# A change to a kernel

A Trainium2 kernel in raw Bass. Each change is traced through the code before it is run; then its result is given, and at the end why.

## The inputs

From the reference program:

~~~python
D_MODEL = 1024
BATCH = 1
SEQ = 128
DEPTH = 1
DEC_BATCH = 1
DEC_SEQ = 512
PAST_LEN = 128
GRID_W = 64
N_HEADS = 8
QK_NOPE = 64
QK_ROPE = 32
V_HEAD = 64
Q_LORA = 256
KV_LORA = 128
ROPE_AXIS = QK_ROPE // 2
ROPE_BASE = 10000.0
ATTN_SCALE = (QK_NOPE + QK_ROPE) ** -0.5
Q_BLOCK = 128
D_CONV = D_MODEL
CONV_W = 3
N_GROUPS = 4
EXP_PER_GROUP = 8
N_EXPERTS = N_GROUPS * EXP_PER_GROUP
TOP_K = 2
D_EXPERT = 256
EPS = 1e-6
IN_COLS = 3 * D_CONV + Q_LORA + KV_LORA + QK_ROPE + 2 * D_MODEL
kernel_name = "hybrid_dit_conv_mla_hmoe_step"
_drawn_inputs = setup_inputs
def setup_inputs(seed: int = 0) -> dict:
    key = jax.random.key(seed)
    ks = jax.random.split(key, 32)
    f32 = jnp.float32
    def nrm(k, shape, scale):
        return jax.random.normal(k, shape, f32) * scale
    def gain(k, shape):
        return 1.0 + 0.05 * jax.random.normal(k, shape, f32)
    L = DEPTH
    return {
        'x_prompt': nrm(ks[0], (BATCH, SEQ, D_MODEL), 1.0),
        'x_sample': nrm(ks[1], (DEC_BATCH, DEC_SEQ, D_MODEL), 1.0),
        'cache_ckv': nrm(ks[2], (DEC_BATCH, DEPTH, PAST_LEN, KV_LORA), 1.0),
        'cache_krope': nrm(ks[3], (DEC_BATCH, DEPTH, PAST_LEN, QK_ROPE), 1.0),
        'c': nrm(ks[4], (DEC_BATCH, D_MODEL), 1.0),
        'c_ctx': nrm(ks[5], (D_MODEL,), 1.0),
        'norm1': gain(ks[6], (L, D_MODEL)),
        'w_ada': nrm(ks[7], (L, D_MODEL, 6 * D_MODEL), D_MODEL ** -0.5),
        'b_ada': nrm(ks[8], (L, 6 * D_MODEL), 0.02),
        'w_in': nrm(ks[9], (L, D_MODEL, IN_COLS), D_MODEL ** -0.5),
        'conv_w': nrm(ks[10], (L, CONV_W, D_CONV), CONV_W ** -0.5),
        'w_conv_out': nrm(ks[11], (L, D_CONV, D_MODEL), D_CONV ** -0.5),
        'q_norm': gain(ks[12], (L, Q_LORA)),
        'w_uq': nrm(ks[13], (L, Q_LORA, N_HEADS * (QK_NOPE + QK_ROPE)), Q_LORA ** -0.5),
        'kv_norm': gain(ks[14], (L, KV_LORA)),
        'w_ukv': nrm(ks[15], (L, KV_LORA, N_HEADS * (QK_NOPE + V_HEAD)), KV_LORA ** -0.5),
        'w_o': nrm(ks[16], (L, N_HEADS * V_HEAD, D_MODEL), (N_HEADS * V_HEAD) ** -0.5),
        'w_mix_out': nrm(ks[17], (L, D_MODEL, D_MODEL), D_MODEL ** -0.5),
        'norm2': gain(ks[18], (L, D_MODEL)),
        'w_grp': nrm(ks[19], (L, D_MODEL, N_GROUPS), D_MODEL ** -0.5),
        'w_exp': nrm(ks[20], (L, D_MODEL, N_EXPERTS), D_MODEL ** -0.5),
        'w_up': nrm(ks[21], (L, N_EXPERTS, D_MODEL, D_EXPERT), D_MODEL ** -0.5),
        'w_gate': nrm(ks[22], (L, N_EXPERTS, D_MODEL, D_EXPERT), D_MODEL ** -0.5),
        'w_down': nrm(ks[23], (L, N_EXPERTS, D_EXPERT, D_MODEL), D_EXPERT ** -0.5),
        'final_norm': gain(ks[24], (D_MODEL,)),
    }
def setup_inputs(seed=0):
    import zlib
    import numpy as np
    out = dict(_drawn_inputs(seed))
    spreads = {}
    factors = {'cache_ckv': 3.464, 'cache_krope': 5.759, 'q_norm': 8.0}
    for name, (base, spread) in spreads.items():
        noise = np.random.default_rng([zlib.crc32(name.encode()), seed]).standard_normal(out[name].shape)
        drawn = base * np.exp(spread * noise) if base else spread * noise
        out[name] = __import__('jax').numpy.asarray(drawn.astype(out[name].dtype))
    for name, factor in factors.items():
        out[name] = (out[name] * factor).astype(out[name].dtype)
    return out
~~~

## The kernel

This version passes the check below. Parts that the changes do not touch are left out, as marked.

~~~python
from contextlib import ExitStack
import numpy as np
import concourse.bass as bass
from concourse import mybir
ALU = mybir.AluOpType
ACT = mybir.ActivationFunctionType
AXX = mybir.AxisListType.X
F32 = mybir.dt.float32
F32R = mybir.dt.float32r
BF16 = mybir.dt.bfloat16
U32 = mybir.dt.uint32
I32 = mybir.dt.int32
P = 128
D = 1024
KD = D // P
N_SAMPLE, N_PROMPT, N_PAST = 512, 128, 128
T = N_SAMPLE + N_PROMPT
NT = T // P
NTS = N_SAMPLE // P
HALF = T // 2
NH, NOPE, ROPE, VH = 8, 64, 32, 64
QK = NOPE + ROPE
QL, KVL = 256, 128
LAT = QL + KVL + ROPE
# ... lines 25 to 33 left out
PIECE = 2048
C_BG, C_CG, C_U, C_LAT = 0, D, 2 * D, 3 * D
C_GC = C_LAT + LAT
C_GM = C_GC + D
# ... lines 38 to 45 left out
HD = D // 2
# ... lines 47 to 78 left out
def build(nc, io):
    es = ExitStack()
    def sem(name):
        return es.enter_context(nc.semaphore(name))
    placed = []
    def sb(name, shape, dt=F32, scope=None):
        placed.append(int(np.prod(shape[1:])) * (2 if dt == BF16 else 4))
        return (scope or es).enter_context(nc.sbuf_tensor(name, shape, dt))
    H2D = nc.dram_tensor("h2_rows", [T, D], F32, kind="Internal").ap()
    YD = nc.dram_tensor("expert_rows", [2 * T, D], F32, kind="Internal").ap()
    GMD = nc.dram_tensor("gate_rows", [P, KD, T], F32, kind="Internal").ap()
    MODW = nc.dram_tensor("mod_rows", [4, P, D // 4], F32, kind="Internal").ap()
# ... lines 91 to 102 left out
    tri_b = sb("tri_b", [P, P], BF16)
    one_b = sb("one_b", [P, P], BF16)
    mixer = ExitStack()
    raw = [sb(f"raw{i}", [P, PIECE], scope=mixer) for i in range(4)]
    rings = ExitStack()
    ada_b = [sb(f"ada_b{i}", [P, 2, D], scope=rings) for i in range(4)]
    rings.close()
    hi = [sb(f"hi{i}", [P, PIECE], F32R, scope=mixer) for i in range(2)]
    lo = [sb(f"lo{i}", [P, PIECE], F32R, scope=mixer) for i in range(2)]
    hT = [sb("hT0", [P, KD, T], F32R, scope=mixer)]
    over_h = ExitStack()
    sgm = sb("sgm", [P, KD, T], scope=over_h)
    over_h.close()
    hT.append(sb("hT1", [P, KD, T], F32R, scope=mixer))
    RINGS = 8 * PIECE * 4 + 2 * KD * T * 4
    part0 = ExitStack()
    x_tok = sb("x_tok", [P, NT, D], scope=part0)
# ... lines 120 to 126 stand in the diff
    cqT = [sb(f"cqT{i}", [P, 2, T], F32R, scope=part1) for i in range(2)]
# ... lines 128 to 133 stand in the diff
    prob = [sb(f"prob{i}", [P, KEYS], scope=part2) for i in range(2)]
    pT = sb("pT", [P, NKT, N_SAMPLE], scope=part2)
    pT_p = sb("pT_p", [P, P], scope=part2)
# ... lines 137 to 144 stand in the diff
    cond = sb("cond", [P, KD, 32], scope=part2)
    bias = sb("bias", [24, D // 4], scope=part2)
    mod = [sb(f"mod{i}", [P, D // 4], scope=part2) for i in range(2)]
    part2.close()
    part3 = ExitStack()
    cT = [sb(f"cT{i}", [P, KD, T], F32R, scope=part3) for i in range(2)]
    merged = sb("merged", [P, KD, T], scope=part3)
    part3c = ExitStack()
    cg_s = [sb(f"cg_s{i}", [P, T], scope=part3c) for i in range(2)]
    u = [sb(f"u{i}", [P, T + 4], scope=part3c) for i in range(2)]
    cv = [sb(f"cv{i}", [P, T + 2], scope=part3c) for i in range(2)]
    part3c.close()
    sg = [sb(f"sg{i}", [P, T], scope=part3) for i in range(2)]
    part3.close()
    mixer.close()
    p6 = ExitStack()
    p6_first = len(placed)
    gain2 = sb("gain2", [P, 2, D], scope=p6)
    shift2 = sb("shift2", [P, 2, D], scope=p6)
    h2s = [sb(f"h2s{i}", [P, D], scope=p6) for i in range(2)]
    norm2_b = sb("norm2_b", [P, D], scope=p6)
# ... lines 166 to 196 left out
    dn_late = sb("w_dn2", [P, 2, D])
    spare = sb("spare", [P, (RINGS - sum(placed) + 31) // 32 * 8])
    assert sum(placed) >= RINGS
    x1 = sb("x1", [P, NT, D])
    gate1 = sb("gate1", [P, 2, D])
    sq2 = sb("sq2", [P, D])
    p7 = ExitStack()
    w_ug = [sb(f"w_ug{i}", [P, 2, 2, 4, DE], scope=p7) for i in range(2)] + ug_late
    early = ExitStack()
    h2T = sb("h2T", [P, KD, T], scope=early)
    early.close()
    w_dn = [sb(f"w_dn{i}", [P, 2, D], scope=p7) for i in range(2)]
    w_dn += [dn_late, sb("w_dn3", [P, 2, D], scope=p7)]
    p7.close()
    p8 = ExitStack()
    ya = [sb(f"ya{i}", [P, 2, D], scope=p8) for i in range(NT)]
    yt = [sb(f"yt{i}", [P, D], scope=p8) for i in range(2)]
    fn_b = sb("fn_b", [P, D], scope=p8)
    p8.close()
    pair = [es.enter_context(nc.psum_tensor(f"pair{i}", [P, 1024], F32)) for i in range(4)]
    bank = [pair[i // 2][:, i % 2 * 512:(i % 2 + 1) * 512] for i in range(8)]
    s_cst, s_vec, s_bc, s_cache, s_bias, s_n2, s_fn = (sem(n) for n in (
# ... lines 219 to 225 stand in the diff
    raw_in = [sem(f"raw_in{i}") for i in range(4)]
    hi_done, lo_done, piece_used = sem("hi_done"), sem("lo_done"), sem("piece_used")
    dchain, achain = sem("dve_chain"), sem("act_chain")
    s_ukv_v = sem("w_ukv_v_in")
    s_vT, c_vT, s_zero, s_cond = sem("vT_ps"), sem("vT_sb"), sem("cond_zeroed"), sem("cond_rdy")
    s_rms0, s_xn, s_xT, s_xTe = sem("rms0"), sem("xn"), sem("xT_ps"), sem("xT_sb")
    s_aff, s_hhi, s_hlo = sem("h_affine"), sem("h_hi"), sem("h_lo")
    s_lat, s_rmsl, s_latn, s_lT, s_lTh, s_lTe = (sem(n) for n in (
        "lat_ps", "rms_lat", "lat_norm", "latT_ps", "latT_hi", "latT_sb"))
    s_kr = sem("k_rope_sb")
    s_q, s_qr, s_tq, s_tqe, s_kv, s_kve = (sem(n) for n in (
        "q_ps", "q_roped", "qT_ps", "qT_sb", "kv_ps", "kv_sb"))
    s_sc, s_mx, s_ex, s_pn, s_tp, s_pe, s_pv, s_oh, s_ol = (sem(n) for n in (
        "scores", "neg_max", "exps", "probs", "pT_ps", "pT_sb", "pv", "o_hi", "o_lo"))
    blk_done, blk_free, gc_free = sem("conv_done"), sem("conv_free"), sem("gate_conv_sb")
    yc_done, yc_free = sem("y_conv_ps"), sem("y_conv_merged")
    gm_done, gm_copied, s_sgm, s_sig, ym_done, ym_free = (sem(n) for n in (
# ... lines 243 to 261 left out
    s_tr, s_xgT, s_si, s_act, s_at, s_aT, s_y, s_xg0 = (sem(n) for n in (
        "xgT_ps", "xgT_sb", "silu_gate", "act_rdy", "actT_ps", "actT_sb", "y_scaled",
        "xg_zeroed"))
    gat, sct = ([sem(f"{n}{i}") for i in range(2)] for n in ("gathered", "scattered"))
    ya_in = [sem(f"ya_in{i}") for i in range(NT)]
    s_ysum = sem("expert_rows_added")
    y_out = [sem(f"y_out{i}") for i in range(2)]
    s_x2, s_rms3, s_yt = sem("x2_rdy"), sem("rms3"), sem("yt_rdy")
    def v3(t, k, c):
        return t[:, 0:k * c].rearrange("p (k c) -> p k c", k=k)
    def halves(p):
        return [bank[2 * p + h][:, 0:HALF] for h in range(2)]
    def both(p):
        return pair[p][:, :].rearrange("p (h c) -> p h c", h=2)[:, :, 0:HALF]
    w_in = io["w_in"][0]
    RQ, RKV, R2, R3 = 8, 16, 40, 56
    kcol = [0, 128, 256, 384, 640, 512]
# ... lines 279 to 291 stand in the diff
            gm_turn[units.index(u_)] = len(gm_turn)
    gm_last = {n: g // 4 for n, g in gm_turn.items() if g % 4 == 3}
    def size_of(n):
        return 4 * 256 if N_O <= n < N_MIX else PIECE
# ... lines 296 to 304 stand in the diff
        return j0 * (each // 2) + (each // 2 * (d - d % 2) + each)
    def wait_alone(eng, sem_, value):
        eng.wait_ge(sem_, value)
        if not isinstance(value, int):
            eng.sem_inc(turns[eng])
    def ring(j0, d):
        return d % RING if isinstance(j0, int) else RING - 2 + d % 2
    def ring_dma(j0, d, each):
        if isinstance(j0, int):
            return each * (d // RING + 1)
        before = FIXED // RING + 1
        return j0 * (each // 2) + (each // 2 * (d - d % 2 - FIXED) + each * before)
    def extra_of(eng):
        eng.wait_ge(s_extra, 1)
        return eng.value_load(extra_i[0:1, 0:1], min_val=FIXED - NE + 2, max_val=X_MAX)
    def sp_moe(sp):
        def expert_of(j0, d):
# ... lines 322 to 324 left out
        def mod_row(st, part):
            return MODW[part].rearrange("(g r) c -> r g c", g=4)[st].partition_broadcast(P)
        def quarters(t):
            return t.rearrange("p (g c) -> p g c", g=4)
        def load_ug(j0, d):
# ... lines 330 to 332 left out
            elif d >= RING:
                sp.wait_ge(s_ug, nth(j0, d - RING))
            e = expert_of(j0, d)
            for n, w in enumerate((io["w_up"], io["w_gate"])):
                sp.dma_start(w_ug[r][:, n], w[0][bass.ds(e, 1)].rearrange("a (h p k) c -> p (a h) k c", h=2, p=P)
                             ).then_inc(ug_in[r], 16)
        def load_down(j0, d):
# ... lines 340 to 342 left out
            elif d >= RING:
                sp.wait_ge(s_dn, nth(j0, d - RING))
            e = expert_of(j0, d)
            sp.dma_start(w_dn[r][:, :, :], io["w_down"][0][bass.ds(e, 1)].rearrange("a (f p) c -> p (a f) c", p=P)
# ... lines 347 to 350 left out
        sp.dma_start(norm2_b[:, :], io["norm2"].partition_broadcast(P)).then_inc(s_n2, 16)
# ... lines 352 to 355 left out
        sp.dma_start(wrt[:, :, 0:NG], io["w_grp"][0].rearrange("(k p) c -> p k c", p=P)).then_inc(s_wr, 16)
        sp.dma_start(wrt[:, :, NG:], io["w_exp"][0].rearrange("(k p) c -> p k c", p=P)).then_inc(s_wr, 16)
# ... lines 358 to 360 left out
        sp.wait_ge(piece_used, N_MIX + 4)
        for st in range(2):
            for h in range(2):
                sp.dma_start(gate2[h * SL:(h + 1) * SL, st, :].rearrange("p (g c) -> p g c", g=2),
                             MODW[3].rearrange("(g r) c -> r g c", g=4)[st][2 * h:2 * h + 2].partition_broadcast(SL)
# ... lines 366 to 382 left out
        sp.dma_start(fn_b[:, :], io["final_norm"].partition_broadcast(P)).then_inc(s_fn, 16)
# ... lines 384 to 394 left out
    def store(sp, i):
        sp.wait_ge(s_yt, i + 1)
        dst = io["y_sample"][0, i * P:(i + 1) * P, :] if i < NTS else io["y_prompt"][0]
        sp.dma_start(dst, yt[i % 2][:, :]).then_inc(y_out[i % 2], 16)
    def pool_moe(pool):
# ... lines 400 to 403 left out
        def index(t, which, s_at, j0, d):
            pool.tensor_copy(t[d % 2][:, :], lists[:, which, bass.ds(j0 + d, 1)]).then_inc(s_at, 1)
            wait_alone(pool, s_at, nth(j0, d))
        h2_half = H2D.rearrange("t (h c) -> (t h) c", h=2)
        y_half = YD.rearrange("t (h c) -> (t h) c", h=2)
        def gather(j0, d):
            p = d % 2
            index(at_g, 0, s_atg, j0, d)
# ... lines 412 to 415 left out
        def scatter(j0, d):
            p = d % 2
            index(at_s, 1, s_ats, j0, d)
# ... lines 419 to 551 left out
    def act_moe(act, link):
        for i in range(NT):
            act.wait_ge(s_mixe, NT + i + 1)
            link(act.activation(sq2[:, :], x1[:, i, :], ACT.Square, accum_out=stat[:, R2 + i:R2 + i + 1]))
            act.activation(stat[:, R2 + 8 + i:R2 + 9 + i], stat[:, R2 + i:R2 + i + 1], ACT.Sqrt,
                           scale=1.0 / D, bias=stat[:, 95:96]).then_inc(s_rms2, 1)
# ... lines 558 to 561 left out
        for c in range(2):
            act.wait_ge(s_lg, c + 1)
            cs = slice(0, N_SAMPLE) if c == 0 else slice(N_SAMPLE, T)
            act.copy(lg36[:, cs], bank[6 + c][0:NG + NE, 0:N_SAMPLE if c == 0 else N_PROMPT]).then_inc(s_lge, 1)
# ... lines 566 to 569 left out
        def xg_out(j0, d):
            act.wait_ge(s_tr, nth(j0, d))
            act.copy(xgT[d % 2][:, :, :], v3(bank[d % 2], 4, P)).then_inc(s_xgT, 1)
# ... lines 573 to 588 left out
        for i in range(NT):
            act.wait_ge(s_x2, i + 1)
            link(act.activation(sq2[:, :], x1[:, i, :], ACT.Square, accum_out=stat[:, R3 + i:R3 + i + 1]))
            act.activation(stat[:, R3 + 8 + i:R3 + 9 + i], stat[:, R3 + i:R3 + i + 1], ACT.Sqrt,
                           scale=1.0 / D, bias=stat[:, 95:96]).then_inc(s_rms3, 1)
    def h2T_out(act, i):
        act.wait_ge(s_h2T, i + 1)
        for b in range(2):
            x = act.copy(h2T[:, 4 * b:4 * b + 4, i * P:(i + 1) * P], v3(bank[2 + 2 * (i % 2) + b], 4, P))
        x.then_inc(s_h2Te, 1)
    def dve_moe(dve, link):
# ... lines 600 to 686 left out
        dve.sem_inc(s_rdy)
# ... lines 688 to 744 left out
    @block.sync
    def _(sp):
        sp.dma_start(cst[:, :], io["consts"]).then_inc(s_cst, 16)
        sp.dma_start(vecs[0:8, :], io["c"][0].rearrange("(k p) -> k p", p=P)).then_inc(s_vec, 16)
        sp.dma_start(vecs[8:16, :], io["c_ctx"].rearrange("(k p) -> k p", p=P)).then_inc(s_vec, 16)
        sp.dma_start(vecs[16:24, :], io["norm1"][0].rearrange("(k p) -> k p", p=P)).then_inc(s_vec, 16)
        sp.dma_start(vecs[24:48, :], io["conv_w"][0].rearrange("w (k p) -> (w k) p", p=P)).then_inc(s_vec, 16)
        sp.dma_start(bias[:, :], io["b_ada"][0].rearrange("(r c) -> r c", c=D // 4)).then_inc(s_bias, 16)
        def x_rows(i):
            return io["x_sample"][0, i * P:(i + 1) * P, :] if i < NTS else io["x_prompt"][0]
        for i in range(NT):
            sp.dma_start(x_tok[:, i, :], x_rows(i)).then_inc(x_in[i], 16)
        def load(n, src, k, c, i=0, step=0):
            if n >= 4:
                wait_alone(sp, lo_done, i * step + (n - 3))
            sp.dma_start(v3(raw[n % 4], k, c), src).then_inc(raw_in[n % 4], 16)
        def kpc(ap):
# ... lines 762 to 772 stand in the diff
            sp.dma_start(t[:, :, :], kpc(io["w_ada"][0][kh * 256:(kh + 1) * 256, b * D:(b + 1) * D])
                         ).then_inc(s_in, 16)
        for q in range(N_ADA1):
# ... lines 776 to 792 stand in the diff
                    load(N_GM + p, kpc(w_in[:, C_GM + p * 256:C_GM + (p + 1) * 256]), KD, 256)
        with sp.Fori(0, 4) as it:
            for q, c0 in enumerate((C_CG, C_U, C_BG, C_GC)):
                load(N_CONV + q, kpc(w_in[:, bass.ds(it * 256 + c0, 256)]), KD, 256, it, 4)
        for mp in range(4):
            load(N_G + mp, kpc(io["w_conv_out"][0][:, mp * 256:(mp + 1) * 256]), KD, 256)
        sp.wait_ge(piece_used, N_G)
        for i in range(2):
            sp.wait_ge(gm_w[i], 16 * (N_CHUNK // 2))
        sp.dma_start(sgm[:, :, :], GMD).then_inc(s_sgm, 16)
        for mp in range(4):
            load(N_O + mp, kpc(io["w_o"][0][:, mp * 256:(mp + 1) * 256]), 4, 256)
        for c in range(2):
            for kh in range(2):
                load(N_MIX + 2 * c + kh,
                     kpc(io["w_mix_out"][0][kh * 512:(kh + 1) * 512, c * 512:(c + 1) * 512]), 4, 512)
        sp.wait_ge(s_mlo, POOL_LO)
# ... lines 810 to 812 left out
        for st in range(2):
            sp.dma_start(gate1[:, st, :].rearrange("p (g c) -> p g c", g=4),
                         MODW[0].rearrange("(g r) c -> r g c", g=4)[st].partition_broadcast(P)).then_inc(s_g1, 16)
# ... lines 816 to 819 left out
    def _(pool):
        pool.memset(cond[:, :, :], 0.0).then_inc(s_zero, 1)
        pool.wait_ge(s_latn, NT)
        pool.dma_start(io["new_ckv"][0, 0], lat[:, NT - 1, QL:QL + KVL]).then_inc(s_latw, 16)
        pool.dma_start(io["new_krope"][0, 0], lat[:, NT - 1, QL + KVL:LAT]).then_inc(s_latw, 16)
        for b in range(2, 6):
            pool.wait_ge(s_mod, b + 1)
            pool.dma_start(MODW[b - 2], mod[b % 2][:, :]).then_inc(mod_w[b % 2], 16)
        for g in range(N_CHUNK):
            j, cs = gm_block(g)
            pool.wait_ge(gm_copied, g + 1)
# ... lines 831 to 836 left out
    def _(pe):
# ... lines 838 to 849 left out
        def ada(q, out):
            b, kh = q // 4, q % 4
            t, s_in, v = ada_buf(q)
            group = [out[32 * g:32 * (g + 1), :] for g in range(4)]
            if kh == 0:
                for g in range(4):
                    r = 4 * b + g
                    pe.matmul(group[g], ident[0:24, r:r + 1].to_broadcast([24, 32]), bias[:, :], start=True, stop=False)
            pe.wait_ge(s_in, v)
            for k in range(2):
                for g in range(4):
                    x = pe.matmul(group[g], cond[:, 2 * kh + k, :], t[:, k, g * 256:(g + 1) * 256],
                                  start=False, stop=(kh == 3 and k == 1))
            x.then_inc(ada_used, 1)
# ... lines 864 to 874 left out
        def mod_turn(b):
            pe.wait_ge(s_mod, b + 1)
            for e in range(2):
                x = pe.transpose(bank[5 - b][:, e * P:(e + 1) * P], mod[b][:, e * P:(e + 1) * P], ident)
            x.then_inc(s_modT, 1)
# ... lines 880 to 882 left out
        pe.wait_ge(s_xTe, 3)
        for q in range(N_ADA1):
            ada(q, bank[6 + q // 4][:, 0:256])
            if q == 5:
                mod_turn(0)
        mod_turn(1)
        pe.wait_ge(s_xTe, NT)
        for kh in range(2):
            n = N_LAT + kh
            pe.wait_ge(lo_done, n + 1)
            wv = [v3(t, 4, LAT) for t in (hi[n % 2], lo[n % 2])]
            for k in range(4):
                kk = 4 * kh + k
                pe.wait_ge(s_hlo, kk + 1)
                for i in range(NT):
                    x = prod(bank[i][:, 0:LAT], [t[:, kk, i * P:(i + 1) * P] for t in hT],
                             [t[:, k, :] for t in wv], kk == 0, kk == KD - 1)
# ... lines 900 to 908 stand in the diff
                pe.transpose(b[:, k * P:(k + 1) * P], lat[:, i, k * P:(k + 1) * P], ident)
            pe.transpose(b[:, 256:384], lat[:, i, QL:QL + KVL], ident)
            pe.transpose(b[0:ROPE, 384:512], lat[:, i, QL + KVL:LAT], ident).then_inc(s_lT, 1)
        pe.wait_ge(lo_done, N_UQ + 1)
        wq = [v3(t, 2, NH * QK) for t in (hi[N_UQ % 2], lo[N_UQ % 2])]
        def q_of(i):
            pe.wait_ge(s_lTe, i + 1)
            if i == 1:
                pe.wait_ge(s_kr, 2)
            if i >= 2:
                pe.wait_ge(s_qr, i - 1)
            for c in range(2):
                for k in range(2):
                    x = prod(bank[2 * (i % 2) + c][:, 0:384], [t[:, k, i * P:(i + 1) * P] for t in cqT],
                             [t[:, k, c * 384:(c + 1) * 384] for t in wq], k == 0, k == 1)
            x.then_inc(s_q if i < NT - 1 else piece_used, 1)
        def q_turn(i):
# ... lines 926 to 930 left out
            for h in range(NH):
# ... lines 932 to 944 left out
        for hp in range(NH // 2):
# ... lines 946 to 951 left out
        for kt in range(NKT + 1):
            pe.wait_ge(s_kve, j - 3)
            prod(bank[j % 4][:, :], [t[:, kt * P:(kt + 1) * P] for t in ckvT],
                 [t[:, NH * NOPE:NH * P] for t in wkv], True, True).then_inc(s_kv if kt < NKT else piece_used, 1)
            j += 1
        def scores(n):
            h, i = units[n]
# ... lines 959 to 968 left out
        def p_turn(n):
            h, i = units[n]
# ... lines 971 to 977 left out
        def pv(h):
            pe.wait_ge(s_pe, h * NT + NT)
            if h >= 1:
                pe.wait_ge(s_ol, h)
# ... lines 982 to 987 left out
        def ada_att(q):
            if q % 4 == 0:
                pe.wait_ge(s_mod, q // 4)
            for e in range(2):
                ada(q + e, bank[7][:, 256:512])
        def gm_chunk(g):
            n, (j, cs) = N_GM + g // 4, gm_block(g)
            if g == 0:
                pe.wait_ge(s_mod, 6)
            else:
                pe.wait_ge(gm_copied, g)
            if g % 4 == 0:
                pe.wait_ge(lo_done, n + 1)
            wv = [v3(t, KD, 256) for t in (hi[n % 2], lo[n % 2])]
            for k in range(KD):
                x = prod(bank[7][:, 0:HALF], [t[:, k, j % 2 * P:(j % 2 + 1) * P] for t in wv],
                         [t[:, k, cs] for t in hT], k == 0, k == KD - 1)
            x.then_inc(piece_used if g % 4 == 3 else gm_done, 1)
        pe.wait_ge(s_kve, j)
        pe.wait_ge(s_tqe, NT)
        scores(0)
        scores(1)
        for n, (h, i) in enumerate(units):
            if n + 2 < len(units):
                scores(n + 2)
            if i == 0 and h >= 1:
                pv(h - 1)
            p_turn(n)
            if (h, i) in ada_turn:
                ada_att(ada_turn[h, i])
# ... lines 1018 to 1025 stand in the diff
                n = N_CONV + p
                pe.wait_ge(lo_done, it * 4 + (n + 1))
                wv = [v3(t, KD, 256) for t in (hi[n % 2], lo[n % 2])]
                for mm in range(2):
# ... lines 1030 to 1035 stand in the diff
                                  k == 0, k == KD - 1)
                    x.then_inc(piece_used if mm else blk_done, 1)
                    q += 1
        def gate_block(n, mm, kk, rhs, out):
            wv = [v3(t, kk, 256) for t in (hi[n % 2], lo[n % 2])]
            for k in range(kk):
                x = prod2(out, [t[:, k, mm * P:(mm + 1) * P] for t in wv],
                          [[t[:, k, c * HALF:(c + 1) * HALF] for t in rhs] for c in range(2)],
                          k == 0, k == kk - 1)
            return x
        pe.wait_ge(blk_free, 25)
        for mp in range(4):
            pe.wait_ge(lo_done, N_G + mp + 1)
            for mm in range(2):
                j = 2 * mp + mm
                if j == 2:
                    pe.wait_ge(gc_free, 9)
                if j >= 4:
                    pe.wait_ge(yc_free, j - 3)
                gate_block(N_G + mp, mm, KD, cT, halves(j % 4)).then_inc(piece_used if mm else yc_done, 1)
        for mp in range(4):
            pe.wait_ge(lo_done, N_O + mp + 1)
            for mm in range(2):
# ... lines 1059 to 1063 left out
                gate_block(N_O + mp, mm, 4, oT, halves(j % 4)).then_inc(piece_used if mm else ym_done, 1)
        pe.wait_ge(ym_free, 8)
        for c in range(2):
            for kh in range(2):
# ... lines 1068 to 1070 left out
                for i in range(NT):
# ... lines 1072 to 1083 left out
                    if i == NT - 1:
                        x.then_inc(piece_used, 1)
                    elif kh == 1:
# ... lines 1087 to 1091 left out
    def _(act):
# ... lines 1093 to 1097 left out
        def split_hi(n, size, i=0, step=0):
            act.wait_ge(raw_in[n % 4], i * (4 * step) + 16 * (n // 4 + 1))
            if n >= 2:
                act.wait_ge(piece_used, i * step + (n - 1))
            act.copy(hi[n % 2][:, 0:size], raw[n % 4][:, 0:size]).then_inc(hi_done, 1)
# ... lines 1103 to 1110 left out
        act.activation(stat[:, 0:NT], stat[:, 0:NT], ACT.Sqrt, scale=1.0 / D, bias=stat[:, 95:96]).then_inc(s_rms0, 1)
        for i in range(NT):
            act.wait_ge(s_xT, i + 1)
            for b in range(2):
                x = act.copy(xnT[:, 4 * b:4 * b + 4, i * P:(i + 1) * P],
                             v3(bank[2 * (i % 3) + b], 4, P))
            x.then_inc(s_xTe, 1)
        split_hi(N_LAT, 4 * LAT)
        for k in range(KD):
            act.wait_ge(s_aff, k + 1)
            act.copy(hT[0][:, k, :], xnT[:, k, :]).then_inc(s_hhi, 1)
            if k == 2:
                split_hi(N_LAT + 1, 4 * LAT)
        split_hi(N_UQ, 2 * NH * QK)
        for i in range(NT):
            act.wait_ge(s_lat, i + 1) if i < NT - 1 else act.wait_ge(piece_used, N_LAT + 2)
            if i == 0:
                act.wait_ge(s_hlo, KD)
            link(act.activation(qtok[0][:, 0:2, :].rearrange("p a b -> p (a b)")[:, 0:128], bank[i][:, 256:384],
                                ACT.Square, accum_out=stat[:, RKV + i:RKV + i + 1]))
            link(act.activation(qtok[0][:, 0:3, :].rearrange("p a b -> p (a b)")[:, 0:256], bank[i][:, 0:256],
                                ACT.Square, accum_out=stat[:, RQ + i:RQ + i + 1]))
        for r, n in ((RQ, QL), (RKV, KVL)):
            x = act.activation(stat[:, r:r + NT], stat[:, r:r + NT], ACT.Sqrt, scale=1.0 / n, bias=stat[:, 95:96])
# ... lines 1135 to 1146 stand in the diff
                     bank[2 + i][0:ROPE, 384:512].unsqueeze(1).to_broadcast([ROPE, NH, P])).then_inc(s_kr, 1)
        for i in range(NT):
            act.wait_ge(s_tq, i + 1)
            for b in range(2):
                x = act.copy(qT[:, 4 * b:4 * b + 4, i * P:(i + 1) * P], v3(bank[4 + 2 * (i % 2) + b], 4, P)[0:QK])
            x.then_inc(s_tqe, 1)
        j = 0
        for hp in range(NH // 2):
            for c in range(2):
                act.wait_ge(s_kv, j + 1)
                for e in range(2):
                    x = act.copy(kT[0:NOPE, 2 * hp + e, c * 384:(c + 1) * 384],
                                 bank[j % 4][e * 64:e * 64 + 64, 0:384])
                x.then_inc(s_kve, 1)
                j += 1
        for kt in range(NKT + 1):
            act.wait_ge(s_kv, j + 1) if kt < NKT else act.wait_ge(piece_used, N_UKV + 1)
            act.copy(V[:, kt, :], bank[j % 4][:, :]).then_inc(s_kve, 1)
# ... lines 1165 to 1173 left out
            else:
                dst, src = prob[b][:, 0:P], bank[2 * b][:, 0:P]
            act.activation(dst, src, ACT.Exp, bias=stat[:, st:st + 1], scale=SCALE,
                           accum_out=stat[:, st + 1:st + 2]).then_inc(s_ex, 1)
        def o_hi(h):
            r = (h % 2) * 64
            act.wait_ge(s_pv, h + 1)
            for c in range(2):
                act.copy(oT[0][r:r + 64, h // 2, c * 256:(c + 1) * 256], bank[6][c * VH:(c + 1) * VH, 0:256])
            act.copy(oT[0][r:r + 64, h // 2, N_SAMPLE:T], bank[6][0:VH, 256:256 + P]).then_inc(s_oh, 1)
        def gm_out(g):
            if g % 4 == 3:
                act.wait_ge(piece_used, N_GM + g // 4 + 1)
            else:
                act.wait_ge(gm_done, g - g // 4 + 1)
            if g < 1:
                act.wait_ge(mod_w[0], 32)
# ... lines 1191 to 1196 stand in the diff
                exps(n + 1)
            if n - 1 in gm_turn:
                gm_out(gm_turn[n - 1])
            act.wait_ge(s_tp, n + 1)
            if i < NTS:
                if i == 0 and h >= 1:
                    act.wait_ge(s_pv, h)
                act.copy(pT[:, :, i * P:(i + 1) * P], v3(pair[2], NKT, P)).then_inc(s_pe, 1)
            else:
                if h >= 1:
                    act.wait_ge(s_pv, h)
# ... lines 1208 to 1225 stand in the diff
            for mm in range(2):
                if mm:
                    act.wait_ge(piece_used, it * 4 + (N_CONV + 4))
                else:
                    act.wait_ge(blk_done, it * 4 + 4)
                m = merged[:, bass.ds(it * 2 + mm, 1), :].rearrange("p a t -> p (a t)")
                for c, o in enumerate(halves(2 + mm)):
                    x = act.activation(m[:, c * HALF:(c + 1) * HALF], o, ACT.Sigmoid)
                x.then_inc(gc_free, 1)
            split_hi(N_CONV + 5, PIECE, it, 4)
        for mp in range(4):
            split_hi(N_G + mp + 2, size_of(N_G + mp + 2))
            if mp == 0:
                act.wait_ge(s_sgm, 16)
            for j in range(2 * mp, 2 * mp + 2):
                act.activation(sgm[:, j, :], sgm[:, j, :], ACT.Sigmoid).then_inc(s_sig, 1)
        for mp in range(4):
            split_hi(N_O + mp + 2, size_of(N_O + mp + 2))
            for k in range(2 * mp, 2 * mp + 2):
                act.wait_ge(ym_free, k + 1)
                act.copy(hT[0][:, k, :], merged[:, k, :]).then_inc(s_mhi, 1)
        for k in range(2, 4):
            split_hi(N_MIX + k, PIECE)
        act_moe(act, link)
    @block.vector
    def _(dve):
        links = [0]
        base = [0, 0]
        def link(x):
            links[0] += 1
            x.then_inc(dchain, 1)
            dve.wait_ge(dchain, base[0] * base[1] + links[0] if base[1] else links[0])
        def split_lo(n, size, i=0, step=0):
            dve.wait_ge(hi_done, i * step + (n + 1))
            dve.tensor_sub(lo[n % 2][:, 0:size], raw[n % 4][:, 0:size],
                           hi[n % 2][:, 0:size].bitcast(F32)).then_inc(lo_done, 1)
        def mod_out(b, src):
# ... lines 1263 to 1270 stand in the diff
        dve.tensor_copy(tri_b[:, :], cst[:, K_TRI:K_TRI + P]).then_inc(s_tri, 1)
        dve.tensor_copy(one_b[:, :], cst[:, K_ONE:K_ONE + P]).then_inc(s_tri, 1)
        dve.wait_ge(s_vT, 1)
        dve.tensor_copy(vT[:, :], bank[7][:, 0:48]).then_inc(c_vT, 1)
        dve.wait_ge(s_rms0, 1)
        link(dve.reciprocal(stat[:, 32:37], stat[:, 0:NT]))
        for i in range(NT):
            dve.tensor_scalar(x_tok[:, i, :], x_tok[:, i, :], stat[:, 32 + i:33 + i], None,
                              ALU.mult).then_inc(s_xn, 1)
        mod_out(0, bank[6][:, 0:256])
        mod_out(1, bank[7][:, 0:256])
        for b in range(2):
            dve.wait_ge(s_modT, b + 1)
            x = dve.tensor_copy(shsc[:, 8 * b:8 * b + 8, :].rearrange("p (g e) s -> p g e s", g=4),
                                bank[5 - b][:, 0:256].rearrange("p (e g r) -> p g e r", e=2, g=4)[:, :, :, 0:2])
            link(x)
        link(dve.scalar_tensor_tensor(out=gain1[:, :, :], in0=shsc[:, 8:16, :], scalar=1.0,
# ... lines 1288 to 1293 left out
        for k in range(KD):
# ... lines 1295 to 1298 left out
            if k == 0:
                split_lo(N_LAT, 4 * LAT)
            else:
                h_lo(k - 1)
            if k == 4:
                split_lo(N_LAT + 1, 4 * LAT)
# ... lines 1305 to 1315 left out
        split_lo(N_UQ, 2 * NH * QK)
        dve.wait_ge(s_bc, 32)
# ... lines 1318 to 1320 left out
        for i in range(NT):
            b = bank[i]
            dve.scalar_tensor_tensor(out=lat[:, i, 0:QL], in0=b[:, 0:QL], scalar=stat[:, 32 + i:33 + i],
                                     in1=qn_b[:, :], op0=ALU.mult, op1=ALU.mult)
            dve.scalar_tensor_tensor(out=lat[:, i, QL:QL + KVL], in0=b[:, QL:QL + KVL],
                                     scalar=stat[:, 37 + i:38 + i], in1=kvn_b[:, :], op0=ALU.mult, op1=ALU.mult)
            if i < NTS:
                x = rope(halfview(lat[:, i:i + 1, QL + KVL:LAT], 1),
                         halfview(b[:, QL + KVL:LAT].unsqueeze(1), 1), i, 1)
                link(x)
                dve.engine_nop().then_inc(s_latn, 1)
            else:
                dve.tensor_copy(lat[:, i, QL + KVL:LAT], b[:, QL + KVL:LAT]).then_inc(s_latn, 1)
        split_lo(N_UKV, NH * P)
# ... lines 1335 to 1342 left out
        for i in range(NT):
            dve.wait_ge(s_q, i + 1) if i < NT - 1 else dve.wait_ge(piece_used, N_UQ + 1)
# ... lines 1345 to 1352 left out
                    link(x)
                else:
                    x = link(dve.tensor_copy(dst, src))
            dve.engine_nop().then_inc(s_qr, 1)
        def top(n):
            i, b = n % NT, n % 2
            dve.wait_ge(s_sc, n + 1)
            if i < NTS:
                link(dve.tensor_reduce(stat[:, 46 + b:47 + b], both(b), mybir.AxisListType.XY, ALU.max))
            else:
                link(dve.tensor_reduce(stat[:, 46 + b:47 + b], bank[2 * b][:, 0:P], AXX, ALU.max))
            dve.tensor_scalar(stat[:, 20 + 4 * b:21 + 4 * b], stat[:, 46 + b:47 + b], -SCALE, None,
                              ALU.mult).then_inc(s_mx, 1)
        def o_lo(h):
            r = (h % 2) * 64
            dve.wait_ge(s_oh, h + 1)
            for p, c0, a, z in ((0, 0, 0, 256), (64, 0, 256, 512), (0, 256, 512, T)):
# ... lines 1370 to 1375 stand in the diff
            b, w = n % 2, KEYS if i < NTS else P
            dve.wait_ge(s_ex, n + 1)
            link(dve.reciprocal(stat[:, 48 + b:49 + b], stat[:, 21 + 4 * b:22 + 4 * b]))
            dve.tensor_scalar(prob[b][:, 0:w], prob[b][:, 0:w], stat[:, 48 + b:49 + b], None,
                              ALU.mult).then_inc(s_pn, 1)
            if n + 2 < len(units):
                top(n + 2)
            if h >= 1 and i == 1:
# ... lines 1384 to 1402 stand in the diff
            dve.wait_ge(blk_free, it * 6 + (n + 1))
        def blk_wait(p, mm):
            if mm:
                dve.wait_ge(piece_used, it * 4 + (N_CONV + p + 1))
            else:
                dve.wait_ge(blk_done, it * 4 + (p + 1))
        with dve.Fori(0, 4) as it:
            base[:] = it, LINKS_CONV
            l0 = links[0]
            for mm in range(2):
                blk_wait(0, mm)
                for c, o in enumerate(halves(mm)):
                    x = dve.tensor_copy(cg_s[mm][:, c * HALF:(c + 1) * HALF], o)
                freed(x, mm + 1)
            split_lo(N_CONV + 2, PIECE, it, 4)
            for mm in range(2):
                blk_wait(1, mm)
# ... lines 1420 to 1431 left out
            split_lo(N_CONV + 3, PIECE, it, 4)
            for mm in range(2):
# ... lines 1434 to 1442 left out
                dve.tensor_sub(c_lo, prod_[:, :], c_hi.bitcast(F32)).then_inc(blk_free, 1)
            split_lo(N_CONV + 4, PIECE, it, 4)
            split_lo(N_CONV + 5, PIECE, it, 4)
# ... lines 1446 to 1448 left out
        for mp in range(4):
            split_lo(N_G + mp + 2, size_of(N_G + mp + 2))
            for mm in range(2):
                j = 2 * mp + mm
                if mm:
                    dve.wait_ge(piece_used, N_G + mp + 1)
                else:
                    dve.wait_ge(yc_done, mp + 1)
                if j == 0:
                    dve.wait_ge(gc_free, 9)
# ... lines 1459 to 1463 left out
        for mp in range(4):
            for mm in range(2):
                j = 2 * mp + mm
                if mm:
                    dve.wait_ge(piece_used, N_O + mp + 1)
# ... lines 1469 to 1476 left out
            split_lo(N_O + mp + 2, size_of(N_O + mp + 2))
# ... lines 1478 to 1480 left out
        split_lo(N_MIX + 2, PIECE)
        def add_y(c, i):
            dve.wait_ge(s_mix, 4 * c + i + 1) if i < NT - 1 else dve.wait_ge(piece_used, N_MIX + 2 * c + 2)
# ... lines 1484 to 1500 left out
        split_lo(N_MIX + 3, PIECE)
        dve.wait_ge(s_n2, 48)
        link(dve.scalar_tensor_tensor(out=gain2[:, :, :], in0=gain2[:, :, :], scalar=1.0,
                                      in1=norm2_b[:, :].unsqueeze(1).to_broadcast([P, 2, D]),
# ... lines 1505 to 1512 left out
INS = ["x_prompt", "x_sample", "cache_ckv", "cache_krope", "c", "c_ctx", "norm1", "w_ada", "b_ada", "w_in",
       "conv_w", "w_conv_out", "q_norm", "w_uq", "kv_norm", "w_ukv", "w_o", "w_mix_out", "norm2", "w_grp",
       "w_exp", "w_up", "w_gate", "w_down", "final_norm"]
OUTS = [("y_prompt", (1, N_PROMPT, D)), ("y_sample", (1, N_SAMPLE, D)),
        ("new_ckv", (1, 1, N_PROMPT, KVL)), ("new_krope", (1, 1, N_PROMPT, ROPE))]
def kernel(**inputs):
# ... lines 1519 to 1523 left out
    io = {name[3:]: nc.dram_tensor(name, a.shape, mybir.dt.from_np(a.dtype), kind="ExternalInput").ap()
          for name, a in arrays.items()}
    for name, shape in OUTS:
        io[name] = nc.dram_tensor(f"out_{name}", shape, F32, kind="ExternalOutput").ap()
    build(nc, io)
    r = run_bass_kernel_spmd(nc, [arrays], core_ids=[0])
    return tuple(r.results[0][f"out_{name}"] for name, _ in OUTS)
~~~

## The check

Each version is built for the chip and then run in the instruction-level simulator with its race detector on. The run must end, and the outputs must be finite and agree with the reference within bounds. A version can fail by a data race, a semaphore race, a deadlock, NaN or inf, wrong values, a read of memory that it has not written, or a refusal by the build. The simulator fills memory that was never written with NaN and refuses most reads of bytes that still belong to an earlier tile.

## Change 1, to the kernel above

~~~diff
--- before.py
+++ after.py
@@ -120,7 +120,7 @@
     xnT = sb("xnT", [P, KD, T], scope=part0)
     sq0 = sb("sq0", [P, D], scope=part0)
     vecs = sb("vecs", [48, P], scope=part0)
-    ada_a = [sb(f"ada_a{i}", [P, 2, D], scope=part0) for i in range(5)]
+    ada_a = [sb(f"ada_a{i}", [P, 2, D], scope=part0) for i in range(6)]
     part0.close()
     part1 = ExitStack()
     lat = sb("lat", [P, NT + 1, LAT], scope=part1)
@@ -128,6 +128,8 @@
     ckvT = [sb(f"ckvT{i}", [P, ALLK], F32R, scope=part1) for i in range(2)]
     qtok = [sb(f"qtok{i}", [P, NH, QK], scope=part1) for i in range(2)]
     rt = [sb(f"rt{i}", [P, NH, 2, 8], scope=part1) for i in range(4)]
+    qn_b = sb("qn_b", [P, QL], scope=part1)
+    kvn_b = sb("kvn_b", [P, KVL], scope=part1)
     part1.close()
     oT = [sb(f"oT{i}", [P, 4, T], F32R, scope=mixer) for i in range(2)]
     part2 = ExitStack()
@@ -137,8 +139,6 @@
     qT = sb("qT", [QK, NH, T], scope=part2)
     kT = sb("kT", [QK, NH, ALLK], scope=part2)
     V = sb("V", [P, NKT + 1, NH * VH], scope=part2)
-    qn_b = sb("qn_b", [P, QL], scope=part2)
-    kvn_b = sb("kvn_b", [P, KVL], scope=part2)
     behind = ExitStack()
     gms = [sb(f"gms{i}", [P, HALF], scope=behind) for i in range(2)]
     behind.close()
@@ -219,7 +219,7 @@
         "cst_in", "vec_in", "norms_in", "cache_in", "ada_bias_in", "norm2_in", "fnorm_in"))
     s_g1, s_sh2, s_g2 = (sem(n) for n in ("gate1_in", "shift2_in", "gate2_in"))
     mod_w = [sem(f"mod_rows_w{i}") for i in range(2)]
-    ada_a_in = [sem(f"ada_a_in{i}") for i in range(5)]
+    ada_a_in = [sem(f"ada_a_in{i}") for i in range(6)]
     ada_b_in = [sem(f"ada_b_in{i}") for i in range(4)]
     ada_used, s_mod, s_modT = sem("ada_used"), sem("mod_sb"), sem("modT_ps")
     x_in = [sem(f"x_in{i}") for i in range(NT)]
@@ -279,13 +279,13 @@
     stream = [0, 0, 0, 0, 1]
     spans = [(0, N_SAMPLE, 0), (N_SAMPLE, T, 1)]
     POOL_LO = 5
-    N_ADA1, N_ADA = 8, 24
+    N_ADA1, N_ADA2, N_ADA = 8, 16, 24
     N_LAT, N_UQ, N_UKV, N_GM, N_CONV, N_G, N_O, N_MIX = 0, 2, 3, 4, 8, 24, 28, 32
     units = [(h, i) for h in range(NH) for i in range(NT)]
-    ada_turn = {(0, 3): 8, (0, 4): 10, (1, 2): 12, (1, 3): 14, (2, 0): 16, (2, 1): 18, (2, 4): 20, (3, 0): 22}
-    mod_turn = {(1, 0): 2, (1, 4): 3, (2, 2): 4, (3, 1): 5}
+    ada_turn = {(0, 3): 16, (0, 4): 18, (1, 2): 20, (1, 3): 22}
+    mod_turn = {(1, 0): 4, (1, 4): 5}
     N_CHUNK = 4 * KD // 2
-    room = units[units.index((3, 3)):]
+    room = units[units.index((2, 1)):units.index((7, 3))]
     gm_turn = {}
     for j, u_ in enumerate(room):
         if (j + 1) * N_CHUNK // len(room) > j * N_CHUNK // len(room):
@@ -296,9 +296,9 @@
     def gm_block(g):
         return g // 2, slice(g % 2 * HALF, (g % 2 + 1) * HALF)
     def ada_buf(q):
-        if q < N_ADA1:
-            return ada_a[q % 5], ada_a_in[q % 5], 16 * (q // 5 + 1)
-        return ada_b[(q - N_ADA1) % 4], ada_b_in[(q - N_ADA1) % 4], 16 * ((q - N_ADA1) // 4 + 1)
+        if q < N_ADA2:
+            return ada_a[q % 6], ada_a_in[q % 6], 16 * (q // 6 + 1)
+        return ada_b[q % 4], ada_b_in[q % 4], 16 * ((q - N_ADA2) // 4 + 1)
     def nth(j0, d):
         return j0 + (d + 1)
     def nth_dma(j0, d, each=16):
@@ -762,11 +762,11 @@
             return ap.rearrange("(k p) c -> p k c", p=P)
         def ada(q):
             t, s_in, _ = ada_buf(q)
-            if q < N_ADA1:
-                if q >= 5:
-                    sp.wait_ge(ada_used, q - 4)
-            elif q < N_ADA1 + 4:
-                sp.wait_ge(piece_used, 3 if q == N_ADA1 else 4)
+            if q < N_ADA2:
+                if q >= 6:
+                    sp.wait_ge(ada_used, q - 5)
+            elif q < N_ADA2 + 4:
+                sp.wait_ge(piece_used, 3 if q == N_ADA2 else 4)
             else:
                 sp.wait_ge(ada_used, q - 3)
             b, kh = q // 4, q % 4
@@ -776,17 +776,19 @@
             ada(q)
         for kh in range(2):
             load(N_LAT + kh, kpc(w_in[kh * 512:(kh + 1) * 512, C_LAT:C_LAT + LAT]), 4, LAT)
-        sp.dma_start(qn_b[:, :], io["q_norm"].partition_broadcast(P)).then_inc(s_bc, 16)
-        sp.dma_start(kvn_b[:, :], io["kv_norm"].partition_broadcast(P)).then_inc(s_bc, 16)
         load(N_UQ, kpc(io["w_uq"][0]), 2, NH * QK)
         sp.wait_ge(lo_done, N_UKV - 3)
         for e, s_in in enumerate((raw_in[N_UKV % 4], s_ukv_v)):
             sp.dma_start(v3(raw[N_UKV % 4][:, e * 512:], NH, 64),
                          io["w_ukv"][0].rearrange("p (h s c) -> s p h c", s=2, h=NH)[e]).then_inc(s_in, 16)
+        for q in range(N_ADA1, 12):
+            ada(q)
         sp.wait_ge(s_hlo, KD)
+        sp.dma_start(qn_b[:, :], io["q_norm"].partition_broadcast(P)).then_inc(s_bc, 16)
+        sp.dma_start(kvn_b[:, :], io["kv_norm"].partition_broadcast(P)).then_inc(s_bc, 16)
         sp.dma_start(lat[:, NT, QL:QL + KVL], io["cache_ckv"][0, 0]).then_inc(s_cache, 16)
         sp.dma_start(lat[:, NT, QL + KVL:LAT], io["cache_krope"][0, 0]).then_inc(s_cache, 16)
-        for q in range(N_ADA1, N_ADA):
+        for q in range(12, N_ADA):
             ada(q)
             if q == 19:
                 for p in range(4):
@@ -900,9 +902,13 @@
                     if kk == KD - 1 and i < NT - 1:
                         x.then_inc(s_lat, 1)
             x.then_inc(piece_used, 1)
+        for q in range(N_ADA1, N_ADA2):
+            ada(q, bank[4 + q // 4][:, 0:256])
         pe.wait_ge(s_latn, NT)
         for i in range(NT + 1):
             b = bank[2 + i]
+            if i >= NT - 1:
+                pe.wait_ge(s_mod, i - 1)
             if i == NT:
                 pe.wait_ge(s_cache, 32)
             for k in range(2 if i < NT else 0):
@@ -1018,8 +1024,6 @@
             if n in gm_turn:
                 gm_chunk(gm_turn[n])
         pv(NH - 1)
-        pe.wait_ge(s_ol, NH)
-        pe.wait_ge(gm_copied, N_CHUNK)
         with pe.Fori(0, 4) as it:
             q = 0
             for p in range(4):
@@ -1030,6 +1034,8 @@
                     pe.wait_ge(blk_free, it * 6 + max(q - 3, 0) + 1)
                     if q == 2:
                         pe.wait_ge(gc_free, it * 2 + 1)
+                        pe.wait_ge(s_ol, NH)
+                        pe.wait_ge(gm_copied, N_CHUNK)
                     for k in range(KD):
                         x = prod2(halves(q % 4), [t[:, k, mm * P:(mm + 1) * P] for t in wv],
                                   [[t[:, k, c * HALF:(c + 1) * HALF] for t in hT] for c in range(2)],
@@ -1135,12 +1141,17 @@
         x.then_inc(s_rmsl, 1)
         act.wait_ge(s_ukv_v, 16)
         split_hi(N_UKV, NH * P)
+        act.wait_ge(s_modT, 2)
+        for b in range(2, 4):
+            act.wait_ge(ada_used, 4 * b + 4)
+            act.copy(mod[b % 2][:, :], bank[4 + b][:, 0:256]).then_inc(s_mod, 1)
         for i in range(NT + 1):
             b = bank[2 + i]
             act.wait_ge(s_lT, i + 1)
             if i < NT:
                 act.copy(cqT[0][:, :, i * P:(i + 1) * P], v3(b, 2, P))
             act.copy(ckvT[0][:, kcol[i]:kcol[i] + P], b[:, 256:384]).then_inc(s_lTh, 1)
+        act.wait_ge(ada_used, N_ADA2)
         for i in range(NT + 1):
             act.wait_ge(s_lTe, i + 1)
             act.copy(kT[NOPE:QK, :, kcol[i]:kcol[i] + P],
@@ -1191,6 +1202,7 @@
             if g >= 2:
                 act.wait_ge(gm_w[g % 2], 16 * (g // 2))
             act.copy(gms[g % 2][:, :], bank[7][:, 0:HALF]).then_inc(gm_copied, 1)
+        act.sem_inc(gc_free)
         exps(0)
         for n, (h, i) in enumerate(units):
             if n + 1 < len(units):
@@ -1208,18 +1220,14 @@
                 act.copy(pT_p[:, :], bank[4][:, 0:P]).then_inc(s_pe, 1)
             if h >= 1 and i == 0:
                 o_hi(h - 1)
-            if (h, i) == (3, 1):
+            if (h, i) == (1, 4):
                 act.wait_ge(ada_used, N_ADA)
                 split_hi(N_GM, PIECE)
-            if (h, i) == (3, 2):
+            if (h, i) == (2, 0):
                 split_hi(N_GM + 1, PIECE)
             if n - 1 in gm_last:
                 split_hi(N_GM + 2 + gm_last[n - 1], PIECE)
         o_hi(NH - 1)
-        gm_out(N_CHUNK - 1)
-        split_hi(N_CONV + 1, PIECE)
-        act.wait_ge(s_ol, NH)
-        act.sem_inc(gc_free)
         with act.Fori(0, 4) as it:
             for q in range(3):
                 split_hi(N_CONV + 2 + q, PIECE, it, 4)
@@ -1263,8 +1271,6 @@
             dve.wait_ge(ada_used, 4 * b + 4)
             if b >= 4:
                 dve.wait_ge(mod_w[b % 2], 16)
-            elif b >= 2:
-                dve.wait_ge(s_modT, b - 1)
             dve.tensor_copy(mod[b % 2][:, :], src).then_inc(s_mod, 1)
         dve.memset(stat[:, 95:96], EPS).then_inc(s_tri, 1)
         dve.wait_ge(s_cst, 16)
@@ -1370,6 +1376,7 @@
                 x = dve.tensor_sub(oT[1][r:r + 64, h // 2, a:z], bank[6][p:p + 64, c0:c0 + z - a],
                                    oT[0][r:r + 64, h // 2, a:z].bitcast(F32))
             x.then_inc(s_ol, 1)
+        dve.sem_inc(blk_free)
         top(0)
         top(1)
         for n, (h, i) in enumerate(units):
@@ -1384,19 +1391,17 @@
                 o_lo(h - 1)
             if (h, i) in mod_turn:
                 mod_out(mod_turn[h, i], bank[7][:, 256:512])
-            if (h, i) in ((3, 2), (3, 3)):
-                split_lo(N_GM + i - 2, PIECE)
+            if (h, i) in ((2, 0), (2, 1)):
+                split_lo(N_GM + i, PIECE)
             if n - 2 in gm_last:
                 split_lo(N_GM + 2 + gm_last[n - 2], PIECE)
         o_lo(NH - 1)
-        split_lo(N_CONV + 1, PIECE)
         for i in range(2):
             dve.wait_ge(mod_w[i], 32)
             dve.wait_ge(gm_w[i], 16 * (N_CHUNK // 2))
         for t in u:
             for a in (0, 513, 643):
                 link(dve.memset(t[:, a:a + (2 if a == 513 else 1)], 0.0))
-        dve.sem_inc(blk_free)
         LINKS_CONV = 10
         def freed(x, n):
             x.then_inc(blk_free, 1)
~~~

### Trace

1. The hunks in order.
   - `ada_a` grows from 5 to 6 buffers of 8 KiB in part0.
   - `qn_b`/`kvn_b` move from part2 to the end of part1.
   - `ada_a_in` becomes 6 semaphores.
   - `N_ADA2 = 16`. `ada_turn` now covers q 16..23, `mod_turn` covers b 4 and 5, and `room` is units (2,1) up to (7,2).
   - `ada_buf` and the SP `ada` waits follow the new split.
   - SP loads q 8..11 before `s_hlo`, then the norms, the caches and q 12..23.
   - PE runs ada q 8..15 into `bank[6]`/`bank[7]` before the `s_latn` wait, and the latent transposes gain `s_mod` waits.
   - PE moves the `s_ol` and `gm_copied` waits inside the conv loop at q == 2.
   - ACT evacuates mod 2 and 3, adds `ada_used >= 16` before the k_rope copies, moves the `gc_free` increment earlier, shifts the split positions, and drops the tail `gm_out`, `split_hi(N_CONV+1)` and `s_ol` wait.
   - DVE drops the `s_modT` wait, moves the `blk_free` increment earlier, shifts the splits, and drops the tail `split_lo`.

2. Buffers of ada_a. For q=8..15 the buffers are 2,3,4,5,0,1,2,3. The values 16*(q//6+1) give 32 for q 6..11 and 48 for q 12..15. Buffers 0..3 get three loads and buffers 4 and 5 get two, which matches. SP waits `ada_used >= q-5`, so q=6 waits for 1, meaning q 0 is consumed. `ada_b[q % 4]` for q=16 is buffer 0 with value 16, and q=20 gives 32. q=20 waits `ada_used >= 17`, which is q=16 consumed.

3. Does part0's ada_a overlap something live? Part1 starts at the same address as part0. Part0 holds x_tok 20 KiB, xnT 20 KiB, sq0 4 KiB, vecs 0.5 KiB, then ada_a from 44.5 KiB to 92.5 KiB.
   - Part1: lat 6*416*4 = 9984 B. cqT is 2 x 5120 = 10240, reaching 20224. ckvT has ALLK = 768 by kcol (640+128), so 2 x 3072 reaches 26368. qtok is 2 x 3072, reaching 32512. rt is 4 x 512, reaching 34560. qn_b adds 1024 (35584) and kvn_b adds 512 (36096).
   - Part1 therefore ends below 44.5 KiB = 45568, so ada_a is clear of part1. lat, cqT and ckvT lie over x_tok and xnT, and qn_b/kvn_b at 34560..36096 lie in xnT (20480..40960).

4. Are qn_b writes ordered after the xnT readers? The DMA waits `s_hlo >= KD`, which comes after DVE's h_lo of every k, and h_lo follows ACT's `s_hhi`. DVE waits `s_bc >= 32` before use. This closes.

5. oT sits after part1: oT is 2 x 10240 from 36096 to 56576, and part2 follows from 56576. These overlap ada_a (45568..94720). The part2 and oT buffers written early are therefore the question. `cond`, `bias` and `mod` are live from the start and must lie beyond part0. Part2 after 56576:
   - prob holds 2 x KEYS*4. KEYS = 640, so 5120, reaching 61696.
   - pT is NKT=5 x 512 x 4 = 10240, reaching 71936. pT_p adds 512, reaching 72448.
   - Then qT 8*640*4 = 20480, reaching 92928, if nothing unseen stands between. kT 8*768*4 = 24576 reaches 117504. V 6*512*4 = 12288 reaches 129792.
   - Cond is far above 94720, so it is safe from ada_a.

6. Which early writes touch ada_a before q 15 is consumed?
   - kT starts near 92928, inside ada_a5 (86528..94720), which q=11 uses last. The k_rope copies into kT follow the new `act.wait_ge(ada_used, N_ADA2)`.
   - qT is written by ACT after that in program order.
   - The DVE q path writes qtok and rt, which are in part1.
   - cqT and ckvT are clear of ada_a.
   - prob is written after the scores.
   - oT is written after pv.
   - V follows on ACT.
   The writes of `kT`, `qT`, `prob`, `oT` and `V` sit behind the wait.

7. Is q 12..15's DMA into ada_a0..3 free of conflict? Their SP waits are `ada_used` 7..10. The q 12 load comes after SP's `s_hlo` wait. Nothing else writes that area until ACT passes ada_used 16. No deadlock arises, since PE reaches ada 8..15 after the latent matmuls, which need only `s_hlo`, `lo_done` 2 and SP's progress. SP waits `lo_done >= N_UKV-3 = 0` before w_ukv. q 8 waits ada_used 3, satisfied by PE's first eight. The loads for N_LAT stand before these. The q 16 load waits piece_used 3, which PE's q_of(4) gives after the turns; SP stays behind without blocking ACT.

8. Banks of ada 8..15: `bank[4 + q // 4]` gives 6 for q 8..11 and 7 for 12..15. The previous bank 6 and 7 contents are mods 0 and 1, evacuated by DVE under s_mod 1 and 2. PE's mod_turn(0) and mod_turn(1) waited `s_mod` 1 and 2. The latent product uses banks 0..4, so the DVE and ACT reads of `bank[i]` are elsewhere.
   - The `start=True` flags use four groups on quadrants 32g of one bank, as before.

9. ACT evacuation: `s_modT >= 2` shows PE read mod[0] and mod[1] for the transposes. Then `ada_used >= 12` and `>= 16` precede the copies from banks 6 and 7, raising s_mod to 3 and 4. Only ACT then increments; DVE's mod 0 and 1 increments are done since s_modT 2 implies s_mod 2. DVE's next mod_out is b=4, whose s_mod increment follows the attention start. Order closes.

10. Latent transposes use `bank[2+i]`, i=0..5, so banks 2..7. i=4 (bank 6) waits s_mod >= 3, and i=5 (bank 7) waits s_mod >= 4. With NT=5, `i >= 4` and `i-1` = 3, 4. Right. Does ACT need those transposes before evacuating? Evacuation needs `s_modT` 2 and `ada_used`, not those transposes. No cycle. Banks 2..4 at i=0..2 wait s_latn NT, and ACT's squares end before s_rmsl, which precedes the normalisation.

11. mod[0] rewrite at b=2 while Pool dumps: Pool waits s_mod 3, dumps mod[0] with mod_w[0] 16, and s_mod 4 dumps mod[1]. Pool first waits `s_latn`. b=4's DVE waits mod_w[0] 16, b=5 waits mod_w[1] 16. PE `ada_att` at q=16 waits s_mod 4, at q=20 waits s_mod 5. mod_turn (1,0):4 follows ada_turn (0,4); (1,4):5 follows (1,3). `ada_used >= 20` and 24 hold. Closes.

12. gm chunks: room is from index 11 to 38, 27 units for 16 chunks. `gm_chunk(0)` waits s_mod 6 and lo_done 5. j=0: 16//27=0, so the first chunk is j=1, unit (2,2).
    - ACT's split_hi(N_GM) is at (1,4) and waits `ada_used >= 24`. hi and raw 0 lie under ada_b; the SP load of gm pieces 0..3 is issued after q 19, as raw was under ada_b. Ada_b (32 KiB) covers raw0..raw3 only, so gm loads would overwrite ada_b unless waited; the sequence 20..23 is keyed to q itself and unchanged.
    - PE at (1,3) does q 22,23, and ACT at (1,4) waits for them; PE's p_turn for (1,4) precedes. No cycle.
    - DVE splits at (2,0), (2,1) give N_GM+0 and +1, with hi_done 5 and 6. ACT's second split is at (2,0), and piece_used >= 4 is long met.

13. gm_last holds chunks 3,7,11,15. Splits: N_GM+2..+5, where +4 and +5 are N_CONV and N_CONV+1. Last chunk 15 is at j=26, unit (7,2), n=37. ACT runs gm_out at n=38 and split_hi(N_GM+2+3 = 9) at n=38; DVE does split_lo(9) at n=39. Both are inside 40 units, replacing the removed tail lines. hi[1] reuse waits piece_used 8, given by chunk 15. Raw 9%4 = raw1 arrives by SP's Fori.

14. Chunk 0's ACT wait mod_w[0] >= 32: b=4 dumped by Pool after s_mod 5. gms lie with `behind`; Pool's mod loop finishes with s_mod 6. Fine, though gms aliases space that V's successor region holds, including bias or cond; `behind` opens before `cond`, so gms can overlay cond, last read at ada 23, which s_mod 6 covers.

15. Conv start: q 0 and 1 now run before `s_ol` and `gm_copied`. halves(0), halves(1) are banks 0..3. Scores use pairs 0 and 1. Their last readers are exps(39) on ACT, and PE's pv(7) waits s_pe 40, after s_pn and s_ex. q=2 uses banks 4,5: pT, last read by ACT's s_pe copy. q=3 uses banks 6,7: o_lo and gm, guarded at q == 2. Closes for banks.

16. The early increments: blk_free reaches 1 before attention; PE waits `it*6 + max(q-3,0)+1`=1 for q 0..3. DVE's next increment is `freed`, waiting it*6+(n+1), monotone. For q=4, value 2 means cg_s freed halves(0). gc_free 1 early: q 2 at it=0 passes, then s_ol and gm_copied guard it. At it=1 gc_free 3 holds.

17. SBUF in conv: cT, merged, cg_s and u overlay part1, oT and part2? Part3 comes after oT, so over part2. DVE's writes of cg_s come after blk_done 1 from PE, after pv(7), which reads pT and V. The u memsets follow mod_w and gm_w waits. gms reads by Pool's DMA close there. ACT's merged write follows piece_used. oT is untouched.
    - DVE memset of u once waited nothing on PE beyond o_lo(7), which needs s_oh 8 and so pv(7); still so.

18. gm_copied 16 at the PE: ACT's gm_out(15) occurs at n=38, so no later wait hangs. `piece_used` order: chunk 15 gives 8, conv 9. Left semaphores balance. SP's x_tok and `ada` DMAs on part0 use 8 KiB more; part0 at 92.5 KiB stays below part2's end, and below cond by 129792. The riskiest access is the kT rope write over ada_a5, closed by `act.wait_ge(ada_used, N_ADA2)`. Another is the cache DMA into lat, over x_tok, still behind `s_hlo`. No fault is forecast; what remains is the q == 19 block.

Verdict before the run: it passes the check (chance of passing: 77 in 100).

### Result

The version failed with a data race.

~~~text
RaceCondition: Single-core race (core 0)
WRITE(ada_a5) without proper synchronization with prior op WRITE(cond) which is Pool instruction #5, but this WRITE is only synchronized with Pool instructions through #4. The current op is SDMA packets on HWDGE queue of SP (qSPDynamicHW) engines 0,1,2,3,4,5,6,7,8,9,10,11,12,13,14,15 (#16 on engine 0).
Prior Instruction I-514 :  PL Memset out=[dt.float32@cond_set:[[256, 128], [1, 256]]] mode=Const constant=0  update:S[cond_zeroed]++1
Current Instruction I-68 :  SP DMACopy out=[dt.float32@ada_a5_set:[[2048, 128], [1024, 2], [1, 1024]]] in=[dt.float32@in_w_ada_set+1573888:[[6144, 128], [786432, 2], [1, 1024]]] queue=qSPDynamicHW mode=Copy oob_is_err=True cce_op=AluOpType.bypass single_packet=False ant_dge_precooked=True  update:S[ada_a_in5]+=16
~~~

## Trying a fix

The message sets SP's load of `ada_a5` (I-68; offset 1573888 = 256*6144+1024, so q = 5) against Pool's `cond` memset (I-514, Pool #5). The load has no wait and is synchronized only through Pool #4. Step 5 put `oT` after part1, but `part1.close()` precedes it, so `oT` reuses part1's start. From there `oT` ends at 20480, `prob` at 25600, `pT` at 35840, `pT_p` at 36352, `qT` at 56832, `kT` at 81408 and `V` at 93696, where `cond` starts. `ada_a5` is 86528..94720, so it covers `cond`. Moving `qn_b`/`kvn_b` out of part2 lowered `cond` from 95232 by 1536. `cond` lives through q 23, so a wait cannot help. Moving them back would put them on `ada_a5`; reserving their width before `behind` keeps every buffer.

~~~diff
--- before.py
+++ after.py
@@ -140,4 +140,5 @@
     kT = sb("kT", [QK, NH, ALLK], scope=part2)
     V = sb("V", [P, NKT + 1, NH * VH], scope=part2)
+    sb("above_ada", [P, QL + KVL], scope=part2)
     behind = ExitStack()
     gms = [sb(f"gms{i}", [P, HALF], scope=behind) for i in range(2)]
~~~

The reserve is 384 floats, so `cond` starts at 95232, beyond 94720; `bias`, `mod` and `gms` return to the passing kernel's addresses, so that stretch of part2 needs no more space than before. On the corrected layout, `qT`, `kT` and `V` overlie `ada_a`, but ACT writes them after `ada_used` 16. Unseen waits, such as those on `s_latw`, and the earlier conv start could still hide a second fault. Chance of passing: 82 in 100.

The patched version passed the check.

The pass confirms that nothing else in the change fails this check; the patched version was not run on a chip. The patch cures the fault and adds no wait. It gives up 1536 B per partition of part2; by the same count 1024 B there would do. The try's addresses took `KEYS` 640, `NKT` 5 and `ALLK` 768, whose definitions are left out, and its doubt over `s_latw` rested on unseen waits. Its remark on moving the norm rows back holds for `qn_b` alone: `qn_b` would fill 93696..94720, inside `ada_a5`, and `kvn_b` would start at 94720, where the ring ends.

## Why change 1 failed

Closing a scope frees its addresses at that line, so the code's order of opens and closes decides what overlaps. Before the change, either of two things alone kept `cond` clear: a ring of five buffers, which ended at 86528, or the two norm rows below `cond`, which put it at 95232. The change took both away.

A chip would be harmed too: the same bytes cannot hold both operands, so the modulation rows would be wrong (not run).

The trace in hindsight. Step 5 ignored `part1.close()` and added 36096 B to every part2 address, so it found "Cond is far above 94720".

Step 6 inherits the error: `kT` lies over `ada_a1` to `ada_a4`, and it is `V` that reaches into `ada_a5`. The `ada_used` wait on ACT still precedes those copies. Step 18 repeats 129792 and the `kT` write over `ada_a5`. In step 17, the wait directly before ACT's write of `merged` is on `piece_used` for `mm` 1 and on `blk_done` for `mm` 0; the `split_hi` calls ahead of both wait on `piece_used` too.

Step 12 places `ada_b` over `raw`. The code allocates `raw` first, then closes `rings` before `hi` and `lo`, so `ada_b` lies over `hi` and `lo`. That is what ACT's `act.wait_ge(ada_used, N_ADA)` before `split_hi(N_GM, PIECE)` guards.

The patched version restores the address of `cond`, 95232, beyond the ring's end at 94720.

To carry over. When a change resizes, adds or moves a buffer in scopes that overlay one another, replay each open and close in code order and recompute in bytes the start and end of every tensor that grows or shifts. Check first the tensors written at kernel start, such as `cond`.
